# A change to a kernel

A Trainium2 kernel in raw Bass. Each change is traced through the code before it is run; then its result is given, and at the end why.

## The inputs

From the reference program:

~~~python
D_MODEL = 1024
BATCH = 1
SEQ = 512
DEPTH = 1
DEC_BATCH = 8
DEC_SEQ = 8
PAST_LEN = 4096
PAGE_SIZE = 128
D_MIX = D_MODEL
D_POOL = D_MIX // 2
D_CONV = D_MIX - D_POOL
POOL_WINDOWS = (2, 4, 8, 16)
N_POOL_GROUPS = len(POOL_WINDOWS)
POOL_GROUP = D_POOL // N_POOL_GROUPS
POOL_STATE = max(POOL_WINDOWS) - 1
CONV_HEADS = 8
CONV_HEAD_DIM = D_CONV // CONV_HEADS
CONV_W = 3
D_IN = D_POOL + 3 * D_CONV
N_EXPERT_GROUPS = 4
EXPERTS_PER_GROUP = 8
N_EXPERTS = N_EXPERT_GROUPS * EXPERTS_PER_GROUP
TOP_K_IN_GROUP = 2
D_EXPERT = D_MODEL // 2
DEEPNORM_ALPHA = (2.0 * DEPTH) ** 0.25
DEEPNORM_BETA = (8.0 * DEPTH) ** -0.25
LN_EPS = 1e-5
kernel_name = "hymba_pool_shortconv_hiermoe_step"
_drawn_inputs = setup_inputs
def setup_inputs(seed: int = 0) -> dict:
    key = jax.random.key(seed)
    ks = jax.random.split(key, 20)
    f32 = jnp.float32
    nrm = lambda k, shape, s: jax.random.normal(k, shape, f32) * s
    return {
        "x_prompt": nrm(ks[0], (BATCH, SEQ, D_MODEL), 1.0),
        "x_sample": nrm(ks[1], (DEC_BATCH, DEC_SEQ, D_MODEL), 1.0),
        "state_pool": nrm(ks[2], (DEC_BATCH, POOL_STATE, D_POOL), 1.0),
        "state_conv": nrm(ks[3], (DEC_BATCH, CONV_W - 1, D_CONV), 1.0),
        "w_in": nrm(ks[4], (D_MODEL, D_IN), D_MODEL ** -0.5),
        "w_pool_map": nrm(ks[5], (N_POOL_GROUPS, POOL_GROUP, POOL_GROUP), POOL_GROUP ** -0.5),
        "pool_scale": 1.0 + nrm(ks[6], (D_POOL,), 0.02),
        "conv_w": nrm(ks[7], (CONV_W, D_CONV), CONV_W ** -0.5),
        "w_out": nrm(ks[8], (D_MIX, D_MODEL), D_MIX ** -0.5 * DEEPNORM_BETA),
        "ln1_g": 1.0 + nrm(ks[9], (D_MODEL,), 0.02),
        "ln1_b": nrm(ks[10], (D_MODEL,), 0.02),
        "w_group": nrm(ks[11], (D_MODEL, N_EXPERT_GROUPS), D_MODEL ** -0.5),
        "b_group": nrm(ks[12], (N_EXPERT_GROUPS,), 0.01),
        "w_expert": nrm(ks[13], (D_MODEL, N_EXPERTS), D_MODEL ** -0.5),
        "b_expert": nrm(ks[14], (N_EXPERTS,), 0.01),
        "w1": nrm(ks[15], (N_EXPERTS, D_MODEL, D_EXPERT), D_MODEL ** -0.5),
        "w3": nrm(ks[16], (N_EXPERTS, D_MODEL, D_EXPERT), D_MODEL ** -0.5),
        "w2": nrm(ks[17], (N_EXPERTS, D_EXPERT, D_MODEL), D_EXPERT ** -0.5 * DEEPNORM_BETA),
        "ln2_g": 1.0 + nrm(ks[18], (D_MODEL,), 0.02),
        "ln2_b": nrm(ks[19], (D_MODEL,), 0.02),
    }
def setup_inputs(seed=0):
    import zlib
    import numpy as np
    out = dict(_drawn_inputs(seed))
    spreads = {}
    factors = {'pool_scale': 11.355, 'b_group': 8.0, 'b_expert': 22.51, 'ln2_g': 8.368, 'ln2_b': 8.213}
    for name, (base, spread) in spreads.items():
        noise = np.random.default_rng([zlib.crc32(name.encode()), seed]).standard_normal(out[name].shape)
        drawn = base * np.exp(spread * noise) if base else spread * noise
        out[name] = __import__('jax').numpy.asarray(drawn.astype(out[name].dtype))
    for name, factor in factors.items():
        out[name] = (out[name] * factor).astype(out[name].dtype)
    return out
~~~

## The kernel

This version passes the check below. Parts that the changes do not touch are left out, as marked.

~~~python
from contextlib import ExitStack
import concourse.bass as bass
from concourse import mybir
F32 = mybir.dt.float32
F32R = mybir.dt.float32r
BF16 = mybir.dt.bfloat16
I32 = mybir.dt.int32
ALU = mybir.AluOpType
ACT = mybir.ActivationFunctionType
AX = mybir.AxisListType
P = 128
D = 1024
KD = D // P
SEQ = 512
NB, NS = 8, 8
T = SEQ + NB * NS
HALF = T // 2
NT = 5
ROWS = [P, P, P, P, NB * NS]
# ... lines 20 to 28 left out
EG, EPG = 4, 8
E = EG * EPG
NR = EG + E
F = 512
KF = F // P
SLOTS = 64
XTILES = (2 * T) // SLOTS
TILES = E + XTILES
NQ = (T - 1) // SLOTS
ALPHA = 2.0 ** 0.25
# ... lines 39 to 45 stand in the diff
KH = KD // 2
B1, B3, BY, BHT = 0, 1, 2, 5
BX, BXT = (3, 6), (4, 7)
BASE = 16512
X_AT = BASE
BLOCKS_AT = X_AT + 4 * NT * D
# ... lines 52 to 57 stand in the diff
    ctx = ExitStack()
# ... lines 59 to 66 stand in the diff
        x_low = at("x_low", X_AT, NT, D, dt=F32R)
        blocks = at("blocks", BLOCKS_AT, 9, BLK)
# ... lines 69 to 84 left out
        io_flat = at("io", MIX_AT, 6 * D)[:, :]
        x_high = at("x_high", MIX_AT, NT, D, dt=F32R)
# ... lines 87 to 92 stand in the diff
            for size in shape[1:]:
                n *= size
            small[0] += (n + 31) // 32 * 32
            return nc.alloc_sbuf_tensor_at(name, shape, dt, offset=offset)
# ... lines 97 to 100 left out
        ye_mem = sb("ye", [P, 2, DH])
        ident = sb("ident", [P, P])
        before = sb("before", [P, P], BF16)
        ones = sb("ones", [P, P], BF16)
        iota = sb("iota", [P, SLOTS])
# ... lines 106 to 112 stand in the diff
        stats = sb("stats", [P, 2, 6])
        mv = sb("mv", [P, 2])
        rstd = sb("rstd", [P, NT, 2])
        std = sb("std", [P, 1])
# ... lines 117 to 131 stand in the diff
        b_router = ye_flat[:, DP + KD * NR:DP + KD * NR + NR]
        win_a = blocks[:, 7, :].rearrange("p (k c) -> p k c", k=KD)
# ... lines 134 to 152 left out
        counts = equal_flat[:, 0:HIST]
# ... lines 154 to 160 stand in the diff
                    n *= s
                a = next(a for a in areas if a[0] + n <= a[1])
# ... lines 163 to 170 left out
        take = router_memory()
# ... lines 172 to 175 left out
        past_cnt = take(E, NQ)
# ... lines 177 to 179 left out
        e_hot = take(NT, 2, EPG)
        top = take(4, NT)
# ... lines 182 to 198 stand in the diff
        win_loaded = [sem(f"win_loaded{c}") for c in range(1, 4)]
# ... lines 200 to 217 left out
        wout_is_high, wout_is_low = sem("wout_is_high"), sem("wout_is_low")
# ... lines 219 to 225 stand in the diff
        logits_done, logits_kept = sem("logits_done"), sem("logits_kept")
# ... lines 227 to 238 left out
        h1_done = sem("h1_done")
# ... lines 240 to 253 stand in the diff
                return 3 * i + {"w1": 0, "w3": 1, "w2": 2}[kind]
            return 6 * m + {"w1": 2 * i, "w3": 2 * i + 1, "w2": 4 + i}[kind]
        block = ctx.enter_context(nc.Block())
        def wait(eng, semaphore, value):
            if not (isinstance(value, int) and value == 0):
                eng.wait_ge(semaphore, value)
        turn_banks = [4, 5, 0, 1, 2, 3, 4, 5, 2, 3]
        def token_rows(tensor_prompt, tensor_sample, j):
            if j < NT - 1:
                return tensor_prompt[0, j * P:(j + 1) * P, :]
            return tensor_sample.rearrange("b s d -> (b s) d")
        @block.sync
        def _(sp):
# ... lines 267 to 292 left out
            def load_in(b, w, e):
                src = w[e] if isinstance(e, int) else w[bass.DynSlice(e, 1)].rearrange("e d f -> (e d) f")
                sp.dma_start(in_block(b).rearrange("p (g c) f -> p g c f", g=2),
                             src.rearrange("(g p c) f -> p g c f", g=2, c=KH)).then_inc(block_loaded[b], 16)
            def load_out(b, e):
# ... lines 298 to 303 stand in the diff
            sp.dma_start(win_b, win[:, :, DP:2 * DP]).then_inc(win_loaded[2], 16)
# ... lines 305 to 307 left out
            sp.dma_start(win_b, wout[:, :, 512:D]).then_inc(wout_loaded[1], 16)
# ... lines 309 to 315 left out
            sp.wait_ge(out_done, NT)
            load_in(6, w1, 2)
            load_in(7, w3, 2)
            sp.wait_ge(out_done, 2 * NT)
# ... lines 320 to 336 stand in the diff
                else:
                    load_out(b, 2 * m + i - 4)
            for n in range(RING, 6 * PAIRS):
                load_next(n)
# ... lines 341 to 374 stand in the diff
# ... lines 375 to 510 left out
            for i in range(NT):
                for j in range(i + 1):
                    mm = pe.matmul(ps[:, 5, i * E:(i + 1) * E], before[:, :] if j == i else ones[:, :], mask[:, j, :],
                                   start=(j == 0), stop=(j == i))
            mm.then_inc(pos_done, 1)
            for j in range(NT):
                mm = pe.matmul(ps[:, 6, 0:E], ones[:, :], mask[:, j, :], start=(j == 0), stop=(j == NT - 1))
            mm.then_inc(count_done, 1)
            def fetch_first(i, before_last=None):
# ... lines 520 to 525 stand in the diff
                    for g in range(2):
                        mm = pe.matmul(ps[64 * g:64 * g + 64, BX[0], :], hot_first[:, i, j, :],
                                       x_tok[:, j, g * DH:(g + 1) * DH], start=(j == 0), stop=(j == NT - 1))
                mm.then_inc(fetched, 1)
            def turn_first(i):
                pe.wait_ge(xe_kept, i + 1)
                v = xe[:, 0, :].rearrange("p (q c) -> p c q", c=KH)
# ... lines 533 to 540 stand in the diff
                            mm = pe.matmul(ps[:, BX[g], :], hot[:, j, :], x[:, j, g * DH:(g + 1) * DH],
                                           start=(j == 0 and x is x_high), stop=(j == NT - 1 and x is x_low))
                    mm.then_inc(fetched, 1)
                    if in_between and g == 0:
                        in_between()
# ... lines 546 to 552 left out
            def into_hidden(kind, b, loads, seq, i):
                done, bank = (h1_done, B1) if kind == "w1" else (h_done, B3)
                w = in_block(b)
                wait(pe, silu_ready if kind == "w1" else h_ready, seq)
                pe.wait_ge(block_loaded[b], loads)
                for k in range(KD):
                    x = xeT[:, k, i * SLOTS:(i + 1) * SLOTS]
                    for g in range(2):
                        mm = pe.matmul(ps[64 * g:64 * g + 64, bank, 0:FH], x, w[:, k, g * FH:(g + 1) * FH],
                                       start=(k == 0), stop=(k == KD - 1))
                mm.then_inc(done, 1)
            def turn_hidden(seq):
                pe.wait_ge(h_ready, seq + 1)
                wait(pe, hT_ready, seq)
                v = h_rows.rearrange("p (q c) -> p c q", c=2)
                for c in range(2):
                    mm = pe.transpose(ps[:, BHT, c * P:(c + 1) * P], v[:, c, :], ident[:, :])
                mm.then_inc(h_turned, 1)
# ... lines 571 to 582 left out
            def first_pair():
# ... lines 584 to 592 left out
                into_hidden("w1", 3, 16, 1, 1)
# ... lines 594 to 600 stand in the diff
                    n = load_of(kind, i, u)
                    return n % RING, rounds * 16 + 16 * (n // RING + 1)
# ... lines 603 to 607 left out
                turn_hidden(s)
# ... lines 609 to 635 stand in the diff
            n_more = pe.value_load(extra[0:1, XTILES:XTILES + 1], min_val=1, max_val=XTILES)
# ... lines 637 to 643 stand in the diff
        @block.scalar
        def _(act):
            def copy(out, in_, **kw):
                return nc.scalar.activation(out, in_, ACT.Copy, **kw)
# ... lines 648 to 752 left out
            def deviation(n, r, eps_):
                act.wait_ge(var_ready, n + 1)
                nc.scalar.activation(std[0:r, :], mv[0:r, 1:2], ACT.Sqrt, bias=eps_[0:r, :]).then_inc(std_ready, 1)
# ... lines 756 to 758 left out
            for j in range(NT):
# ... lines 760 to 766 stand in the diff
            act.wait_ge(diff_ready, 2)
            nc.scalar.activation(top[:, 3, :], top[:, 2, :], ACT.Exp).then_inc(exp_ready, 1)
            def silu_of(seq):
                wait(act, h_ready, seq)
                act.wait_ge(h1_done, seq + 1)
# ... lines 772 to 775 left out
            def keep_xeT_first(i):
                act.wait_ge(xe_turned, i + 1)
                for h in range(2):
                    last = copy(xeT[:, h * KH:(h + 1) * KH, i * SLOTS:(i + 1) * SLOTS],
                                ps[:, BXT[0], :].rearrange("p (c g s) -> p c g s", c=KH, g=2)[:, :, h, :])
                last.then_inc(xeT_ready, 1)
            def keep_xe(m):
                for g in range(2):
                    act.wait_ge(fetched, 2 * m + g + 1)
                    copy(xe[:, g, :], ps[:, BX[g], :]).then_inc(xe_kept, 1)
            def keep_xeT(m):
                for g in range(2):
# ... lines 788 to 840 stand in the diff
# ... lines 841 to 843 left out
            g.affine_select(out=ident[:, :], in_=ident[:, :], compare_op=ALU.not_equal, fill=1.0, base=0,
                            pattern=[[-1, P]], channel_multiplier=1).then_inc(consts_made, 1)
# ... lines 846 to 849 left out
            g.iota(counts, [[1, HIST]], base=1, channel_multiplier=0,
                   allow_small_or_imprecise_dtypes=True).then_inc(fills_made, 1)
# ... lines 852 to 855 left out
# ... lines 856 to 862 stand in the diff
            g.memset(tokval[64:P, NT - 1:NT], 0.0).then_inc(consts_made, 1)
            pool.wait_ge(consts_made, 2)
            for c in range(NG):
# ... lines 866 to 869 left out
                g.tensor_copy(vtail[:, c, HIST:VTAIL].rearrange("p (b t) -> p b t", b=NB),
                              v[:, PV:VEXT].rearrange("p (b t) -> p b t", b=NB)[:, :, NS:]).then_inc(vtail_kept, 1)
            for c in range(NG):
                pool.wait_ge(in_dve, c + 1)
                v = vext[c % 2]
# ... lines 875 to 911 stand in the diff
            steps = [0]
            deviations = [0]
            def settled(ins):
                steps[0] += 1
                ins.then_inc(step, 1)
                dve.wait_ge(step, steps[0])
# ... lines 918 to 1021 left out
            def deviation_of(row, r):
                v.bn_stats(stats[0:r, 0, :], row[:, 0:512])
                settled(v.bn_stats(stats[0:r, 1, :], row[:, 512:D]))
                settled(v.bn_aggr(mv[0:r, :], stats[0:r, :, :].rearrange("p a b -> p (a b)")))
                dve.sem_inc(var_ready, 1)
            def scale_of(r, scale):
                deviations[0] += 1
                dve.wait_ge(std_ready, deviations[0])
                settled(v.reciprocal(scale, std[0:r, :]))
# ... lines 1031 to 1040 left out
            def keep_logits(j):
                r = ROWS[j]
                dve.wait_ge(logits_done, j + 1)
                v.tensor_tensor(logits[0:r, j, :], ps[0:r, 6 + j % 2, 0:NR], b_router[0:r, :], ALU.add).then_inc(logits_kept, 1)
            for j in range(NT):
                residual(0, j).then_inc(out_kept, 1)
            dve.wait_ge(ln1_loaded, 32)
# ... lines 1048 to 1054 stand in the diff
            keep_logits(1)
# ... lines 1056 to 1112 left out
            def make_hot(m, last=False):
                wait(dve, fetched, 2 * m)
                for i in range(2):
                    match_slots(2 * m + i)
                    if not (last and i):
                        move_rel(2 * m + i)
                    sum_choices(2 * m + i, hot[:, :, i * SLOTS:(i + 1) * SLOTS])
# ... lines 1120 to 1148 left out
            v.tensor_scalar(rel[:, :], rel[:, :], -2.0 * SLOTS, None, ALU.add).then_inc(rel_moved, 1)
            v.tensor_tensor(hot_col, row(iota[:, :], A), col.unsqueeze(2).to_broadcast([P, A, SLOTS]), ALU.is_equal)
            settled(v.tensor_tensor(hot_tile, row(iota[:, 0:TILES], A),
# ... lines 1152 to 1160 stand in the diff
            settled(v.tensor_tensor(over[0:1], upto[0:1].unsqueeze(1).to_broadcast([1, XTILES, E]),
                                    iota[0:1, 0:XTILES].unsqueeze(2).to_broadcast([1, XTILES, E]), ALU.is_le))
            settled(v.tensor_reduce(over_n[0:1], over[0:1], AX.X, ALU.add))
# ... lines 1164 to 1175 stand in the diff
                dve.wait_ge(h_done, seq + 1)
                v.scalar_tensor_tensor(h_rows, silu, slot_gate[:, bass.DynSlice(seq, 1)], ps[:, B3, 0:FH],
                                       ALU.mult, ALU.mult).then_inc(h_ready, 1)
            def keep_hT(seq):
                dve.wait_ge(h_turned, seq + 1)
                v.tensor_copy(hT, ps[:, BHT, 0:2 * P].rearrange("p (c s) -> p c s", c=2)).then_inc(hT_ready, 1)
# ... lines 1182 to 1210 stand in the diff
                    dve.wait_ge(fetched, (i + PAIRS) * 2)
                    dve.wait_ge(rel_moved, i + E)
                    dve.wait_ge(hot_ready, i + (E + 1))
                    v.tensor_tensor(equal[:, :, :], iota[:, :].unsqueeze(1).to_broadcast([P, A, SLOTS]),
                                    rel[:, :].unsqueeze(2).to_broadcast([P, A, SLOTS]), ALU.is_equal).then_inc(matched, 1)
                    dve.wait_ge(matched, i + (E + 2))
                    v.tensor_scalar(rel[:, :], rel[:, :], -float(SLOTS), None, ALU.add).then_inc(rel_moved, 1)
# ... lines 1218 to 1238 stand in the diff
def kernel(**inputs):
# ... lines 1240 to 1253 left out
~~~

## The check

Each version is built for the chip and then run in the instruction-level simulator with its race detector on. The run must end, and the outputs must be finite and agree with the reference within bounds. A version can fail by a data race, a semaphore race, a deadlock, NaN or inf, wrong values, a read of memory that it has not written, or a refusal by the build. The simulator fills memory that was never written with NaN and refuses most reads of bytes that still belong to an earlier tile.

## Change 1, to the kernel above

~~~diff
--- before.py
+++ after.py
@@ -39,7 +39,9 @@
 EPS = 1e-5
 PAIR = 2 * SLOTS
 PAIRS = E // 2
-RING = 9
+RING = 8
+YR, ZR = 4, 4
+FAR = 8192.0
 BLK = KD * F
 FH = F // 2
 DH = D // 2
@@ -52,6 +54,7 @@
 MIX_AT = BLOCKS_AT + 4 * 9 * BLK
 HOT_AT = MIX_AT + 4 * NT * D
 SMALL_AT = HOT_AT + 4 * D
+END_AT = BLOCKS_AT + 4 * 8 * BLK
 def build(nc, x_prompt, x_sample, state_pool, state_conv, w_in, w_pool_map, pool_scale, conv_w, w_out,
           ln1_g, ln1_b, w_group, b_group, w_expert, b_expert, w1, w3, w2, ln2_g, ln2_b,
           y_prompt, y_sample, pool_prompt, conv_prompt, pool_sample, conv_sample):
@@ -59,8 +62,10 @@
     with ctx:
         def sem(name):
             return ctx.enter_context(nc.semaphore(name))
-        sums_dram = nc.dram_tensor("expert_sums", (T + SLOTS, D), F32).ap()
-        half_rows = sums_dram.rearrange("t (g d) -> (t g) d", g=2)
+        first_dram = nc.dram_tensor("first_outputs", (T, D), F32).ap()
+        first_rows = first_dram.rearrange("t (g d) -> (t g) d", g=2)
+        prompt_rows = y_prompt[0].rearrange("t (g d) -> (t g) d", g=2)
+        sample_rows = y_sample.rearrange("b s (g d) -> (b s g) d", g=2)
         def at(name, offset, *shape, dt=F32):
             return nc.alloc_sbuf_tensor_at(name, [P, *shape], dt, offset=offset)
         x_tok = at("x_tok", X_AT, NT, D)
@@ -87,6 +92,11 @@
         hot = at("hot", HOT_AT, NT, PAIR, dt=F32R)
         hot_first = at("hot_first", HOT_AT, 2, NT, SLOTS)
         silu = at("silu", HOT_AT + 4 * NT * PAIR, FH)[:, :]
+        final_row = at("final_row", HOT_AT + 4 * NT * PAIR + 4 * FH, TILES, dt=I32)
+        sample_row = at("sample_row", HOT_AT + 4 * NT * PAIR + 4 * FH + 224, TILES, dt=I32)
+        prev_mem = at("prev", END_AT, ZR, DH)
+        ln2 = at("ln2", END_AT + 4 * ZR * DH, 2, DH)
+        ye_more = at("ye_more", END_AT + 4 * (ZR + 2) * DH, 2, DH)
         small = [SMALL_AT]
         def sb(name, shape, dt=F32):
             offset, n = small[0], {F32: 4, I32: 4, BF16: 2}[dt]
@@ -106,7 +116,7 @@
         rev = sb("rev", [P, EPG])
         edges = sb("edges", [P, NQ])
         tokval = sb("tokval", [P, NT])
-        pad_row = sb("pad_row", [P, 1])
+        row_shift = sb("row_shift", [P, 1])
         half_of = sb("half_of", [P, 1])
         chan = sb("chan", [P, NG, 4])
         logits = sb("logits", [P, NT, NR])
@@ -117,15 +127,17 @@
         eps = sb("eps", [P, 2])
         gates = sb("gates", [P, NT, 2])
         rel = sb("rel", [P, 2 * NT])
-        slot_row = sb("slot_row", [P, TILES], I32)
+        first_row = sb("first_row", [P, TILES], I32)
         slot_gate = sb("slot_gate", [P, TILES])
-        scatter_idx = sb("scatter_idx", [P, 1], I32)
+        slot_first = sb("slot_first", [P, TILES])
         extra = sb("extra", [1, XTILES + 1], I32)
         def in_block(b):
             return blocks[:, b, :].rearrange("p (k f) -> p k f", k=KD)
         def out_block(b):
             return blocks[:, b, :].rearrange("p (k d) -> p k d", k=KF)
-        ye = [ye_mem[:, u, :] for u in range(2)]
+        ye = [ye_mem[:, u, :] for u in range(2)] + [ye_more[:, u, :] for u in range(2)]
+        prev = [prev_mem[:, w, :] for w in range(ZR)]
+        row_idx = [rstd[:, j, :].bitcast(I32) for j in (3, 4)]
         ye_flat = ye_mem[:, :, :].rearrange("p a b -> p (a b)")
         w_map = ye_flat[:, 0:NG * P].rearrange("p (g e) -> p g e", g=NG)
         w_router = ye_flat[:, DP:DP + KD * NR].rearrange("p (k c) -> p k c", k=KD)
@@ -154,7 +166,7 @@
         xe = ln1[:, 0, :].rearrange("p (g d) -> p g d", g=2)
         xeT = ln1[:, 1, :].rearrange("p (k s) -> p k s", k=KD)
         def router_memory():
-            areas = [[2734, NT * D]]
+            areas = [[3216, NT * D]]
             def take(*shape):
                 n = 1
                 for s in shape:
@@ -182,17 +194,12 @@
         best = take(NT)
         lift = take(NT)
         cnt, further, upto, first = take(E), take(E), take(E), take(E)
-        pos, quot, base, expert, tile_no, col = [take(NT * 2) for _ in range(6)]
+        pos, quot, base, expert, tile_no, col, later = [take(NT * 2) for _ in range(7)]
         hot_col = io_flat[:, 0:640].rearrange("p (a c) -> p a c", a=10)
         hot_tile = io_flat[:, 640:640 + 10 * TILES].rearrange("p (a c) -> p a c", a=10)
-        slot_val = io_flat[:, 1140:1140 + 20 * TILES].rearrange("p (a b c) -> p a b c", a=10, b=2)
-        over = io_flat[:, 2140:2140 + XTILES * E].rearrange("p (a e) -> p a e", a=XTILES)
+        slot_val = io_flat[:, 1140:1140 + 30 * TILES].rearrange("p (a b c) -> p a b c", a=10, b=3)
+        over = io_flat[:, 2640:2640 + XTILES * E].rearrange("p (a e) -> p a e", a=XTILES)
         over_n = take(XTILES)
-        SHARED = 2
-        head = blocks[:, 0:3, :].rearrange("p a b -> p (a b)")
-        total = head[:, 0:NT * D].rearrange("p (j d) -> p j d", j=NT)
-        normed = head[:, NT * D:NT * 2 * D].rearrange("p (j d) -> p j d", j=NT)
-        ln2 = head[:, NT * 2 * D:NT * 2 * D + 2 * D].rearrange("p (a d) -> p a d", a=2)
         ps = ctx.enter_context(nc.psum_tensor("ps", [P, 8, 512], F32))
         x_loaded = [sem(f"x_loaded{j}") for j in range(NT)]
         value_loaded = [sem(f"value_loaded{c}") for c in range(NG)]
@@ -219,7 +226,7 @@
         tail_turned, tail_kept = sem("tail_turned"), sem("tail_kept")
         tail_stored = sem("tail_stored")
         out_done, out_kept = sem("out_done"), sem("out_kept")
-        x1_ready, x1_stored = sem("x1_ready"), sem("x1_stored")
+        x1_ready = sem("x1_ready")
         var_ready, std_ready = sem("var_ready"), sem("std_ready")
         x1_turned = sem("x1_turned")
         x1T_ready = sem("x1T_ready")
@@ -240,14 +247,18 @@
         h_done, silu_ready, h_ready = sem("h_done"), sem("silu_ready"), sem("h_ready")
         h_turned, hT_ready = sem("h_turned"), sem("hT_ready")
         y_done, y_kept = sem("y_done"), sem("y_kept")
-        index_ready, issued = sem("index_ready"), sem("issued")
-        scattered = sem("scattered")
+        y_filled = sem("y_filled")
+        first_cleared, first_stored = sem("first_cleared"), sem("first_stored")
+        prev_cleared = sem("prev_cleared")
+        prev_loaded = [sem(f"prev_loaded{w}") for w in range(ZR)]
+        prev_added = sem("prev_added")
+        final_ready = sem("final_ready")
+        final_stored = [sem(f"final_stored{w}") for w in range(ZR)]
         ln2_loaded = sem("ln2_loaded")
-        total_loaded = [sem(f"total_loaded{j}") for j in range(NT)]
-        bias_ready, centred = sem("bias_ready"), sem("centred")
-        gained = sem("gained")
-        dve_out, pool_out = sem("dve_out"), sem("pool_out")
-        out_stored = sem("out_stored")
+        index_ready = sem("index_ready")
+        more_loaded, more_stored = sem("more_loaded"), sem("more_stored")
+        more_step, more_seen = sem("more_step"), sem("more_seen")
+        issued = sem("issued")
         step = sem("step")
         def load_of(kind, i, m):
             if isinstance(m, int) and m == 0:
@@ -298,6 +309,8 @@
                 src = w2[e] if isinstance(e, int) else w2[bass.DynSlice(e, 1)].rearrange("e f d -> (e f) d")
                 sp.dma_start(out_block(b).rearrange("p (g c) d -> p g c d", g=2),
                              src.rearrange("(g p c) d -> p g c d", g=2, c=KF // 2)).then_inc(block_loaded[b], 16)
+            for j in range(NT):
+                sp.dma_start(first_dram[j * P:j * P + ROWS[j], :], token_rows(x_prompt, x_sample, j)).then_inc(first_cleared, 16)
             sp.wait_ge(w_low, 4)
             sp.dma_start(win_a, win[:, :, 3 * DP:4 * DP]).then_inc(win_loaded[1], 16)
             sp.wait_ge(w_low, 8)
@@ -320,17 +333,21 @@
             load_in(0, w1, 0)
             load_in(3, w1, 1)
             load_in(4, w3, 1)
-            load_in(8, w1, 3)
-            def load_next(n):
-                b = n % RING
-                freed = n - RING
-                m, i = freed // 6, freed % 6
+            for g in range(2):
+                half = slice(g * DH, (g + 1) * DH)
+                sp.dma_start(ln2[64 * g:64 * g + 64, 0, :], ln2_g[half].partition_broadcast(SLOTS)).then_inc(ln2_loaded, 16)
+                sp.dma_start(ln2[64 * g:64 * g + 64, 1, :], ln2_b[half].partition_broadcast(SLOTS)).then_inc(ln2_loaded, 16)
+            def block_free(n):
+                m, i = (n - RING) // 6, (n - RING) % 6
                 if m == 0:
                     sp.wait_ge((h1_done, h_done, y_done)[i % 3], i // 3 + 1)
                 elif i < 4:
                     sp.wait_ge((h1_done, h_done)[i % 2], 2 * m + i // 2 + 1)
                 else:
                     sp.wait_ge(y_done, 2 * m + i - 3)
+            def load_next(n):
+                b = n % RING
+                block_free(n)
                 m, i = n // 6, n % 6
                 if i < 4:
                     load_in(b, (w1, w3)[i % 2], 2 * m + i // 2)
@@ -341,34 +358,19 @@
             sp.wait_ge(extra_ready, 1)
             n_more = sp.value_load(extra[0:1, XTILES:XTILES + 1], min_val=1, max_val=XTILES)
             e = sp.value_load(extra[0:1, 0:1], min_val=0, max_val=E - 1)
-            sp.wait_ge(h_done, E - 2)
-            load_in(6, w1, e)
-            sp.wait_ge(y_done, E - 3)
-            load_in(7, w3, e)
-            sp.wait_ge(y_done, E - 2)
-            load_out(8, e)
+            block_free(6 * PAIRS)
+            load_in(0, w1, e)
+            block_free(6 * PAIRS + 1)
+            load_in(1, w3, e)
+            block_free(6 * PAIRS + 2)
+            load_out(2, e)
             with sp.If(n_more > 1):
                 with sp.Fori(1, n_more) as v:
                     sp.wait_ge(y_done, v + E)
                     e = sp.value_load(extra[0:1, bass.DynSlice(v, 1)], min_val=0, max_val=E - 1)
-                    load_in(6, w1, e)
-                    load_in(7, w3, e)
-                    load_out(8, e)
-            sp.wait_ge(h1_done, E)
-            sp.dma_start(ln2[:, 0, :], ln2_g.partition_broadcast(P)).then_inc(ln2_loaded, 16)
-            sp.dma_start(ln2[:, 1, :], ln2_b.partition_broadcast(P)).then_inc(ln2_loaded, 16)
-            sp.wait_ge(y_done, E)
-            sp.wait_ge(scattered, n_more * 16 + 16 * E)
-            for j in range(NT):
-                r = ROWS[j]
-                sp.dma_start(total[0:r, j], sums_dram[j * P:j * P + r]).then_inc(total_loaded[j], 16)
-            for j in (0, 2, 1, 3, 4):
-                if j < SHARED:
-                    sp.wait_ge(pool_out, j + 1)
-                else:
-                    sp.wait_ge(dve_out, j - SHARED + 1)
-                sp.dma_start(token_rows(y_prompt, y_sample, j), normed[0:ROWS[j], j, :]).then_inc(out_stored, 16)
-            sp.wait_ge(out_stored, 16 * NT)
+                    load_in(0, w1, e)
+                    load_in(1, w3, e)
+                    load_out(2, e)
         @block.tensor
         def _(pe):
             x_view = x_tok[:, :, :].rearrange("p j (q k) -> p j k q", k=KD)
@@ -520,6 +522,7 @@
                 pe.wait_ge(hot_ready, i + 1)
                 if i:
                     pe.wait_ge(xe_kept, i)
+                    pe.wait_ge(y_filled, i)
                 for j in range(NT):
                     if before_last and j == NT - 1:
                         before_last()
@@ -533,8 +536,9 @@
                 for c in range(KH):
                     mm = pe.transpose(ps[:, BXT[0], c * P:(c + 1) * P], v[:, c, :], ident[:, :])
                 mm.then_inc(xe_turned, 1)
-            def fetch_pair(m, hot_due, in_between=None):
+            def fetch_pair(m, hot_due, filled, in_between=None):
                 pe.wait_ge(hot_ready, hot_due)
+                pe.wait_ge(y_filled, filled)
                 for g in range(2):
                     for j in range(NT):
                         for x in (x_high, x_low):
@@ -594,7 +598,7 @@
                 into_hidden("w3", 4, 16, 1, 1)
                 pe.wait_ge(x_low_ready, NT)
                 pe.wait_ge(table_ready, 1)
-                fetch_pair(1, 4, lambda: turn_hidden(1))
+                fetch_pair(1, 4, 2, lambda: turn_hidden(1))
                 down(5, 16, 1, lambda: turn_pair(1))
             def pair(m, u, rounds):
                 def where(kind, i):
@@ -609,27 +613,29 @@
                 into_hidden("w3", *where("w3", 1), s + 1, 1)
                 down(*where("w2", 0), s)
                 turn_hidden(s + 1)
-                fetch_pair(m + 1, 2 * m + 4)
+                fetch_pair(m + 1, 2 * m + 4, 2 * m + 2)
                 down(*where("w2", 1), s + 1, lambda: turn_pair(m + 1))
             def extra_tile(v):
                 s = E + v
-                into_hidden("w1", 6, 16 * (v + 11), s, 0)
-                into_hidden("w3", 7, 16 * (v + 11), s, 0)
+                into_hidden("w1", 0, 16 * (v + 13), s, 0)
+                into_hidden("w3", 1, 16 * (v + 13), s, 0)
                 turn_hidden(s)
-                down(8, 16 * (v + 11), s)
+                down(2, 16 * (v + 13), s)
             def token_table():
                 pe.wait_ge(table_rhs_ready, 1)
                 for a in range(2 * NT):
                     for g in range(2):
-                        mm = pe.matmul(ps[64 * g:64 * g + 64, 7, 0:2 * TILES], hot_col[:, a, :],
+                        mm = pe.matmul(ps[64 * g:64 * g + 64, 7, 0:3 * TILES], hot_col[:, a, :],
                                        slot_val[:, a, :, :].rearrange("p b c -> p (b c)"), start=(a == 0),
                                        stop=(a == 2 * NT - 1))
                 mm.then_inc(table_done, 1)
             keep_warm(12)
             first_pair()
-            with pe.Fori(0, PAIRS // 3) as n:
-                for u in (1, 2, 3):
-                    pair(n * 3 + u, u, n * 2)
+            with pe.Fori(0, 3) as n:
+                for u in (1, 2, 3, 4):
+                    pair(n * 4 + u, u, n * 3)
+            for m in (13, 14, 15):
+                pair(m, m, 0)
             pe.wait_ge(xeT_ready, 2 * PAIRS + 2)
             extra_tile(0)
             pe.wait_ge(extra_ready, 1)
@@ -637,7 +643,7 @@
             with pe.If(n_more > 1):
                 with pe.Fori(1, n_more) as v:
                     m = v + PAIRS
-                    fetch_pair(m, v + (2 * PAIRS + 2))
+                    fetch_pair(m, v + (2 * PAIRS + 2), v + E)
                     turn_pair(m)
                     pe.wait_ge(xeT_ready, 2 * m + 2)
                     extra_tile(v)
@@ -760,7 +766,6 @@
                 if j + 1 < NT:
                     deviation(j + 1, ROWS[j + 1], eps[:, 0:1])
                 act.wait_ge(x1_ready, j + 1)
-                act.dma_start(sums_dram[j * P:(j + 1) * P, :], x_tok[:, j, :]).then_inc(x1_stored, 16)
                 keep_x1T(j)
             act.wait_ge(diff_ready, 1)
             nc.scalar.activation(g_exp, g_tmp, ACT.Exp).then_inc(exp_ready, 1)
@@ -788,53 +793,72 @@
                     act.wait_ge(xe_turned, 2 * m + g + 1)
                     copy(xeT[:, g * KH:(g + 1) * KH, :],
                          ps[:, BXT[g], :].rearrange("p (c s) -> p c s", c=KH)).then_inc(xeT_ready, 1)
-            def keep_y(u, seq):
-                wait(act, scattered, (seq - 1) * 16 if not isinstance(seq, int) or seq > 1 else 0)
-                act.wait_ge(y_done, seq + 1)
-                copy(ye[u], ps[:, BY, :]).then_inc(y_kept, 1)
+            def fill_first():
+                copy(ye[0], ps[:, BX[0], :]).then_inc(y_filled, 1)
+            def fill_second():
+                nc.scalar.activation(ye[1], ps[:, BX[0], :], ACT.Identity, scale=slot_first[:, 1:2]).then_inc(y_filled, 1)
+            def fill_y(u, i, t):
+                for g in range(2):
+                    half = slice(64 * g, 64 * g + 64)
+                    last = nc.scalar.activation(ye[u][half, :], ps[64 * i:64 * i + 64, BX[g], :], ACT.Identity,
+                                                scale=slot_first[64 * i:64 * i + 64, bass.DynSlice(t, 1)])
+                last.then_inc(y_filled, 1)
+            def y_free(t):
+                if t >= YR:
+                    act.wait_ge(first_stored, 16 * (t - YR + 1))
+                    wait(act, prev_added, t - YR)
             def high_of_x1(j):
                 copy(x_high[:, j, :], x_tok[:, j, :]).then_inc(x_high_ready, 1)
+            def spread(t):
+                act.wait_ge(var_ready, t + NT)
+                nc.scalar.activation(std[:, :], rstd[:, 1, 1:2], ACT.Sqrt, bias=eps[:, 1:2]).then_inc(std_ready, 1)
+            def fill_pair(m):
+                for i in range(2):
+                    y_free(2 * m + i)
+                    fill_y((2 * m + i) % YR, i, 2 * m + i)
             def pair(m):
                 s = 2 * m
                 silu_of(s)
                 silu_of(s + 1)
-                keep_y(0, s)
+                spread(s - 1)
                 keep_xe(m + 1)
                 keep_xeT(m + 1)
-                keep_y(1, s + 1)
+                if m + 1 < PAIRS:
+                    fill_pair(m + 1)
+                else:
+                    y_free(E)
+                    fill_y(E % YR, 0, E)
+                spread(s)
             keep_xe_first(0)
+            fill_first()
             keep_xeT_first(0)
             silu_of(0)
             act.wait_ge(table_ready, 1)
             for j in range(NT):
                 high_of_x1(j)
             keep_xe_first(1)
+            fill_second()
             keep_xeT_first(1)
-            keep_y(0, 0)
             silu_of(1)
             keep_xe(1)
             keep_xeT(1)
-            keep_y(1, 1)
-            with act.Fori(1, PAIRS) as m:
+            fill_pair(1)
+            for m in range(1, PAIRS):
                 pair(m)
             silu_of(E)
-            keep_y(0, E)
+            spread(E - 1)
+            spread(E)
             act.wait_ge(extra_ready, 1)
             n_more = act.value_load(extra[0:1, XTILES:XTILES + 1], min_val=1, max_val=XTILES)
             with act.If(n_more > 1):
                 with act.Fori(1, n_more) as v:
                     keep_xe(v + PAIRS)
                     keep_xeT(v + PAIRS)
+                    act.wait_ge(first_stored, (v + E) * 16)
+                    act.wait_ge(prev_added, v + (E - 1))
+                    fill_y(1, 0, v + E)
                     silu_of(v + E)
-                    act.wait_ge(scattered, (v + E) * 16)
-                    keep_y(1, v + E)
-            for j in range(NT):
-                r = ROWS[j]
-                deviation(NT + j, r, eps[:, 1:2])
-                if j < SHARED:
-                    act.wait_ge(bias_ready, j + 1)
-                    nc.scalar.activation(normed[0:r, j, :], total[0:r, j, :], ACT.Identity, bias=rstd[0:r, j, 1:2],
-                                         scale=rstd[0:r, j, 0:1]).then_inc(centred, 1)
+                    spread(v + E)
         @block.gpsimd
         def _(pool):
             g = nc.gpsimd
@@ -856,7 +880,6 @@
             g.iota(iota[:, :], [[1, SLOTS]], base=0, channel_multiplier=0, allow_small_or_imprecise_dtypes=True)
             g.iota(rev[:, :], [[-1, EPG]], base=EPG, channel_multiplier=0, allow_small_or_imprecise_dtypes=True)
             g.iota(edges[:, :], [[SLOTS, NQ]], base=SLOTS, channel_multiplier=0, allow_small_or_imprecise_dtypes=True)
-            g.iota(pad_row[:, :], [[0, 1]], base=T + 1, channel_multiplier=1, allow_small_or_imprecise_dtypes=True)
             g.iota(tokval[:, :], [[P, NT]], base=1, channel_multiplier=1,
                    allow_small_or_imprecise_dtypes=True).then_inc(fills_made, 1)
             pool.wait_ge(fills_made, 4)
@@ -875,37 +898,74 @@
                 g.tensor_copy(utail[:, c, 0:CHIST], v[:, PU - CHIST:PU])
                 g.tensor_copy(utail[:, c, CHIST:UTAIL].rearrange("p (b t) -> p b t", b=NB),
                               v[:, PU:UEXT].rearrange("p (b t) -> p b t", b=NB)[:, :, NS:]).then_inc(utail_kept, 1)
-            def add_outputs(u, seq):
-                wait(pool, scattered, seq * 16)
-                g.tensor_copy(scatter_idx[:, :], slot_row[:, bass.DynSlice(seq, 1)]).then_inc(index_ready, 1)
-                pool.wait_ge(index_ready, seq + 1)
-                pool.wait_ge(y_kept, seq + 1)
-                pool.sem_inc(issued, 1)
-                g.indirect_dma_start(out=half_rows[:, :],
-                                     out_offset=bass.IndirectOffsetOnAxis(ap=scatter_idx[:, 0:1], axis=0),
-                                     in_=ye[u], in_offset=None, bounds_check=last_row,
-                                     oob_is_err=True, compute_op=ALU.add).then_inc(scattered, 16)
-            last_row = pool.to_reg(2 * (T + SLOTS) - 1)
+            def rows_at(idx):
+                return bass.IndirectOffsetOnAxis(ap=idx, axis=0)
+            def store_first(u, idx):
+                return g.indirect_dma_start(out=first_rows[:, :], out_offset=rows_at(idx), in_=ye[u], in_offset=None,
+                                            bounds_check=last_row, oob_is_err=False)
+            def load_prev(w, idx):
+                return g.indirect_dma_start(out=prev[w], out_offset=None, in_=first_rows[:, :], in_offset=rows_at(idx),
+                                            bounds_check=last_row, oob_is_err=False)
+            def send_prompt(w, idx):
+                return g.indirect_dma_start(out=prompt_rows[:, :], out_offset=rows_at(idx), in_=prev[w], in_offset=None,
+                                            bounds_check=last_prompt_row, oob_is_err=False)
+            def send_sample(w, idx):
+                return g.indirect_dma_start(out=sample_rows[:, :], out_offset=rows_at(idx), in_=prev[w], in_offset=None,
+                                            bounds_check=last_sample_row, oob_is_err=False)
+            def store(t):
+                pool.wait_ge(y_kept, t + 1)
+                store_first(t % YR, first_row[:, t:t + 1]).then_inc(first_stored, 16)
+            def load(t):
+                w = (t - 1) % ZR
+                pool.wait_ge(first_stored, 16 * t)
+                wait(pool, final_stored[w], 32 * ((t - 1) // ZR))
+                load_prev(w, final_row[:, t:t + 1]).then_inc(prev_loaded[w], 16)
+            def send(t):
+                w = (t - 1) % ZR
+                pool.wait_ge(final_ready, t)
+                send_prompt(w, final_row[:, t:t + 1]).then_inc(final_stored[w], 16)
+                send_sample(w, sample_row[:, t:t + 1]).then_inc(final_stored[w], 16)
+            last_row = pool.to_reg(2 * T - 1)
+            last_prompt_row = pool.to_reg(2 * SEQ - 1)
+            last_sample_row = pool.to_reg(2 * NB * NS - 1)
+            pool.wait_ge(out_done, 2 * NT)
+            g.memset(prev_mem[:, :, :], 0.0).then_inc(prev_cleared, 1)
             pool.wait_ge(table_ready, 1)
-            pool.wait_ge(x1_stored, 16 * NT)
-            for seq in range(2):
-                add_outputs(seq, seq)
-            with pool.Fori(1, PAIRS) as m:
-                for u in range(2):
-                    add_outputs(u, 2 * m + u)
-            add_outputs(0, E)
+            pool.wait_ge(prev_cleared, 1)
+            pool.wait_ge(first_cleared, 16 * NT)
+            store(0)
+            load(1)
+            store(1)
+            load(2)
+            for t in range(2, E):
+                store(t)
+                send(t - 1)
+                load(t + 1)
+            send(E - 1)
+            send(E)
+            store(E)
             pool.wait_ge(extra_ready, 1)
             n_more = pool.value_load(extra[0:1, XTILES:XTILES + 1], min_val=1, max_val=XTILES)
+            for w in range(ZR):
+                pool.wait_ge(final_stored[w], 32 * (E // ZR))
             with pool.If(n_more > 1):
                 with pool.Fori(1, n_more) as v:
-                    add_outputs(1, v + E)
-            pool.wait_ge(ln2_loaded, 32)
-            for j in range(SHARED):
-                row = normed[0:ROWS[j], j, :]
-                pool.wait_ge(centred, j + 1)
-                g.tensor_tensor(row, row, ln2[0:ROWS[j], 0, :], ALU.mult).then_inc(gained, 1)
-                pool.wait_ge(gained, j + 1)
-                g.tensor_tensor(row, row, ln2[0:ROWS[j], 1, :], ALU.add).then_inc(pool_out, 1)
+                    g.tensor_copy(row_idx[0][:, 0:1], first_row[:, bass.DynSlice(v + E, 1)]).then_inc(index_ready, 1)
+                    g.tensor_copy(row_idx[0][:, 1:2], final_row[:, bass.DynSlice(v + E, 1)]).then_inc(index_ready, 1)
+                    g.tensor_copy(row_idx[1][:, 0:1], sample_row[:, bass.DynSlice(v + E, 1)]).then_inc(index_ready, 1)
+                    pool.wait_ge(index_ready, v * 3)
+                    pool.wait_ge(first_stored, (v + E) * 16)
+                    pool.sem_inc(issued, 1)
+                    load_prev(0, row_idx[0][:, 1:2]).then_inc(more_loaded, 16)
+                    pool.wait_ge(y_kept, v + (E + 1))
+                    pool.sem_inc(issued, 1)
+                    store_first(1, row_idx[0][:, 0:1]).then_inc(first_stored, 16)
+                    pool.wait_ge(final_ready, v + E)
+                    pool.sem_inc(issued, 1)
+                    send_prompt(0, row_idx[0][:, 1:2]).then_inc(more_stored, 16)
+                    send_sample(0, row_idx[1][:, 0:1]).then_inc(more_stored, 16)
+                    pool.wait_ge(more_stored, v * 32)
+                    pool.wait_ge(first_stored, (v + (E + 1)) * 16)
         @block.vector
         def _(dve):
             v = nc.vector
@@ -1048,7 +1108,7 @@
             dve.wait_ge(router_loaded, 64)
             dve.wait_ge(consts_made, 2)
             settled(v.tensor_scalar(half_of[:, :], tokval[:, 0:1], float(SLOTS + 1), None, ALU.is_ge))
-            v.scalar_tensor_tensor(pad_row[:, :], half_of[:, :], -float(SLOTS), pad_row[:, :], ALU.mult, ALU.add)
+            v.tensor_scalar(row_shift[:, :], half_of[:, :], -2.0, None, ALU.add)
             for j in range(4):
                 norm1(j)
             keep_logits(0)
@@ -1152,9 +1212,19 @@
                                     tile_no.unsqueeze(2).to_broadcast([P, A, TILES]), ALU.is_equal))
             hot4 = hot_tile.rearrange("p (n k) c -> p n k c", k=2)
             val5 = slot_val.rearrange("p (n k) b c -> p n k b c", k=2)
+            seq_no = tile_no.rearrange("p (n k) -> p n k", k=2)
+            after = later.rearrange("p (n k) -> p n k", k=2)
+            for k in range(2):
+                last = v.tensor_tensor(after[:, :, k], seq_no[:, :, k], seq_no[:, :, 1 - k], ALU.is_gt)
+            settled(last)
+            for k in range(2):
+                last = v.tensor_tensor(after[:, :, k], after[:, :, k], tokval[:, :], ALU.mult)
+            settled(last)
             for k in range(2):
                 v.tensor_tensor(val5[:, :, k, 0, :], hot4[:, :, k, :],
                                 tokval[:, :].unsqueeze(2).to_broadcast([P, NT, TILES]), ALU.mult)
+                v.tensor_tensor(val5[:, :, k, 2, :], hot4[:, :, k, :],
+                                after[:, :, k].unsqueeze(2).to_broadcast([P, NT, TILES]), ALU.mult)
                 last = v.tensor_tensor(val5[:, :, k, 1, :], hot4[:, :, k, :],
                                        gates[:, :, k].unsqueeze(2).to_broadcast([P, NT, TILES]), ALU.mult)
             last.then_inc(table_rhs_ready, 1)
@@ -1164,12 +1234,19 @@
             v.tensor_scalar(extra[0:1, 0:XTILES], over_n[0:1], float(E - 1), None, ALU.min)
             v.tensor_scalar(extra[0:1, XTILES:XTILES + 1], upto[0:1, E - 1:E], 1.0, None, ALU.max).then_inc(extra_ready, 1)
             dve.wait_ge(table_done, 1)
-            token = ps[:, 7, 0:TILES]
-            empty = past_cnt.rearrange("p e q -> p (e q)")[:, 0:TILES]
+            token, again = ps[:, 7, 0:TILES], ps[:, 7, 2 * TILES:3 * TILES]
+            none, line, far = [past_cnt.rearrange("p e q -> p (e q)")[:, i * TILES:(i + 1) * TILES] for i in range(3)]
             v.tensor_copy(slot_gate[:, :], ps[:, 7, TILES:2 * TILES])
-            settled(v.tensor_scalar(empty, token, 0.0, pad_row[:, :], ALU.is_equal, ALU.mult))
-            settled(v.scalar_tensor_tensor(empty, token, -1.0, empty, ALU.add, ALU.add))
-            settled(v.tensor_scalar(slot_row[:, :], empty, 2.0, half_of[:, :], ALU.mult, ALU.add))
+            v.tensor_scalar(slot_first[:, :], again, 0.0, None, ALU.is_equal)
+            v.tensor_copy(line, token)
+            settled(v.tensor_scalar(far, again, 2.0, row_shift[:, :], ALU.mult, ALU.add))
+            settled(v.scalar_tensor_tensor(far, slot_first[:, :], FAR, far, ALU.mult, ALU.add))
+            settled(v.tensor_tensor(none, line, again, ALU.is_equal))
+            v.tensor_copy(final_row[:, :], far)
+            settled(v.tensor_scalar(line, line, 2.0, row_shift[:, :], ALU.mult, ALU.add))
+            settled(v.scalar_tensor_tensor(first_row[:, :], none, FAR, line, ALU.mult, ALU.add))
+            settled(v.tensor_scalar(none, far, float(2 * SEQ), FAR, ALU.is_lt, ALU.mult))
+            settled(v.scalar_tensor_tensor(sample_row[:, :], far, -float(2 * SEQ), none, ALU.add, ALU.add))
             dve.sem_inc(table_ready, 1)
             def products(seq):
                 dve.wait_ge(silu_ready, seq + 1)
@@ -1182,29 +1259,63 @@
             def low_of_x1(j):
                 dve.wait_ge(x_high_ready, j + 1)
                 v.tensor_tensor(x_low[:, j, :], x_tok[:, j, :], x_high[:, j, :], ALU.subtract).then_inc(x_low_ready, 1)
+            def add_y(u, seq):
+                dve.wait_ge(y_filled, seq + 1)
+                dve.wait_ge(y_done, seq + 1)
+                v.tensor_tensor(ye[u], ye[u], ps[:, BY, :], ALU.add).then_inc(y_kept, 1)
+            own, other, both_of, gap = mv[:, :], rstd[:, 0, :], rstd[:, 1, :], rstd[:, 2, :]
+            def finish(t, u, w, in_order):
+                dve.wait_ge(y_kept, t + 1)
+                in_order(v.tensor_tensor(prev[w], prev[w], ye[u], ALU.add))
+                dve.sem_inc(prev_added, 1)
+                in_order(v.bn_stats(stats[:, 0, :], prev[w]))
+                in_order(v.bn_aggr(own, stats[:, 0, :]))
+                v.tensor_copy(other[0:64, :], own[64:128, :])
+                in_order(v.tensor_copy(other[64:128, :], own[0:64, :]))
+                v.tensor_tensor(both_of, own, other, ALU.add)
+                in_order(v.tensor_tensor(gap, own, other, ALU.subtract))
+                in_order(v.scalar_tensor_tensor(gap[:, 0:1], gap[:, 0:1], 0.25, gap[:, 0:1], ALU.mult, ALU.mult))
+                v.tensor_scalar(gap[:, 1:2], both_of[:, 0:1], 0.5, None, ALU.mult)
+                in_order(v.scalar_tensor_tensor(both_of[:, 1:2], both_of[:, 1:2], 0.5, gap[:, 0:1], ALU.mult, ALU.add))
+                dve.sem_inc(var_ready, 1)
+                v.scalar_tensor_tensor(prev[w], prev[w], gap[:, 1:2], ln2[:, 0, :], ALU.subtract, ALU.mult)
+                dve.wait_ge(std_ready, t + NT)
+                in_order(v.reciprocal(gap[:, 0:1], std[:, :]))
+                v.scalar_tensor_tensor(prev[w], prev[w], gap[:, 0:1], ln2[:, 1, :], ALU.mult, ALU.add).then_inc(final_ready, 1)
+            def final(t):
+                w = (t - 1) % ZR
+                dve.wait_ge(prev_loaded[w], 16 * ((t - 1) // ZR + 1))
+                if t == 1:
+                    dve.wait_ge(ln2_loaded, 64)
+                finish(t, t % YR, w, settled)
             products(0)
             keep_hT(0)
             make_hot(1)
-            dve.wait_ge(x1_stored, 16 * NT)
+            add_y(0, 0)
             for j in range(NT):
                 low_of_x1(j)
             products(1)
             keep_hT(1)
             make_hot(2)
-            with dve.Fori(1, PAIRS - 2) as m:
-                for i in range(2):
-                    products(2 * m + i)
-                    keep_hT(2 * m + i)
-                make_hot(m + 2)
-            for i in range(2):
-                products(2 * PAIRS - 4 + i)
-                keep_hT(2 * PAIRS - 4 + i)
-            make_hot(PAIRS, True)
-            for i in range(2):
-                products(2 * PAIRS - 2 + i)
-                keep_hT(2 * PAIRS - 2 + i)
+            add_y(1, 1)
+            for m in range(1, PAIRS):
+                products(2 * m)
+                keep_hT(2 * m)
+                final(2 * m - 1)
+                products(2 * m + 1)
+                add_y(2 * m % YR, 2 * m)
+                keep_hT(2 * m + 1)
+                if m < PAIRS - 2:
+                    make_hot(m + 2)
+                elif m == PAIRS - 2:
+                    make_hot(PAIRS, True)
+                final(2 * m)
+                add_y((2 * m + 1) % YR, 2 * m + 1)
             products(E)
             keep_hT(E)
+            final(E - 1)
+            add_y(E % YR, E)
+            final(E)
             n_more = dve.value_load(extra[0:1, XTILES:XTILES + 1], min_val=1, max_val=XTILES)
             with dve.If(n_more > 1):
                 with dve.Fori(1, n_more) as i:
@@ -1218,21 +1329,15 @@
                     v.tensor_tensor(hot[:, :, 0:SLOTS], both[:, :, 0, :], both[:, :, 1, :], ALU.add).then_inc(hot_ready, 1)
                     products(i + E)
                     keep_hT(i + E)
-            for j in range(NT):
-                r, row_j = ROWS[j], total[0:ROWS[j], j, :]
-                scale, bias = rstd[0:r, j, 0:1], rstd[0:r, j, 1:2]
-                dve.wait_ge(total_loaded[j], 16)
-                deviation_of(row_j, r)
-                if j < SHARED:
-                    scale_of(r, scale)
-                    v.scalar_tensor_tensor(bias, mv[0:r, 0:1], -1.0, scale, ALU.mult, ALU.mult).then_inc(bias_ready, 1)
-                else:
-                    if j == SHARED:
-                        dve.wait_ge(ln2_loaded, 32)
-                    v.scalar_tensor_tensor(row_j, row_j, mv[0:r, 0:1], ln2[0:r, 0, :], ALU.subtract, ALU.mult)
-                    scale_of(r, scale)
-                    v.scalar_tensor_tensor(normed[0:r, j, :], row_j, scale, ln2[0:r, 1, :], ALU.mult,
-                                           ALU.add).then_inc(dve_out, 1)
+                    add_y(1, i + E)
+                    dve.wait_ge(more_loaded, i * 16)
+                    count = [0]
+                    def in_order(ins):
+                        count[0] += 1
+                        ins.then_inc(more_step, 1)
+                        dve.wait_ge(more_step, i * 8 + (count[0] - 8))
+                        dve.sem_inc(more_seen, 1)
+                    finish(i + E, 1, 0, in_order)
 _INS = ["x_prompt", "x_sample", "state_pool", "state_conv", "w_in", "w_pool_map", "pool_scale", "conv_w", "w_out",
         "ln1_g", "ln1_b", "w_group", "b_group", "w_expert", "b_expert", "w1", "w3", "w2", "ln2_g", "ln2_b"]
 _OUTS = [(1, SEQ, D), (NB, NS, D), (1, HIST, DP), (1, CHIST, DP), (NB, HIST, DP), (NB, CHIST, DP)]
~~~

### Trace

1. Hunks in order.
 - Constants: RING 9 to 8, new YR, ZR, FAR, and END_AT at block 8.
 - DRAM: `sums_dram` becomes `first_dram`, with row views of both outputs.
 - SBUF: `final_row` and `sample_row` behind `silu`; `prev`, `ln2`, `ye_more` at END_AT; `pad_row` to `row_shift`, `scatter_idx` to `slot_first`; `row_idx` in `rstd` rows 3 and 4.
 - Router: area start 2734 to 3216, `later` added, `slot_val` has three fields, `over` moves, the `head` views go.
 - Semaphores: new sets for fill, store, load and send.
 - sync: fills `first_dram` with the input rows, loads ln2 early, gains `block_free`, loses the tail.
 - tensor: waits on `y_filled`, new ring arithmetic, 3*TILES columns in bank 7.
 - scalar: `fill_y` and `spread` replace `keep_y`; loop unrolled.
 - gpsimd: store, load and send replace the accumulating scatter.
 - vector: index table, `add_y`, `finish`; the final norm moves into the tile loop.

2. Space. BLK is 4096 words. At END_AT: prev 4*512, ln2 2*512, ye_more 2*512, together 4096 words, exactly block 8. In the hot area: 640 + 256 words = 3584 bytes, final_row 200 bytes, sample_row from 3808 to 4008, under 4096. Router scratch: slot_val 1140 to 2640, over 576 words to 3216, and takes begin at 3216. The takes are partly left out, so whether 1904 words suffice cannot be summed; the printed ones (among them past_cnt 256, e_hot 80, four E vectors 128, seven tens 70) are small. The small area grows by 192 bytes; its total is not printed in full.

3. Does anything still use block 8 when the new tenants arrive? `load_in(8, w1, 3)` is gone. The memset waits `pool.wait_ge(out_done, 2 * NT)`, and the ln2 loads follow the same sync wait that guarded the old load of block 8. The first `ye_more` write is fill_y for t=2, after `fetched` 4, later on PE than out_done. The guard that served block 8 before covers all three tenants.

4. Ring. Load 8 is pair 1's w1 for i=1; it goes to block 0 after `block_free(8)`, freed 0, h1_done 1. Four pairs are 24 loads, three rounds of 8, and PE uses `pair(n * 4 + u, u, n * 3)`: n=2, u=4 gives m=12. Pairs 13 to 15 use m directly. Each block gets 12 loads through n=95, so extra tile 0 needs 16*13, as written. Freed loads 88, 89, 90 give y_done 29, y_done 30, h1_done 31: blocks 0, 1, 2. The counts agree.

5. Index table. `row_shift` is half - 2, so `line` = 2*token + half, token being zero based. A slot that is the token's later one has again == token, so `none`=1 and first_row lies near 8192, beyond 1151. An earlier slot has again=0 and stores. An empty slot has both zero: first_row is 8190 or 8191, final_row the same. For sample tokens final_row is 1024 to 1151, beyond 1023 for the prompt, and sample_row is 0 to 127; prompt rows give r + 7168, skipped. No index is negative. A token's two experts differ, so its tiles differ and exactly one is later. Each dependent DVE step follows a `settled`, and no operation takes two PSUM inputs: `none` compares SBUF `line` with PSUM `again`. The Trainium skill's VectorE page says the drain alone does not make a same-engine read safe; these waits supply what it asks.

6. Fill layout. The first tiles sit as (half, slot) on partitions, so `fill_first` copies straight; tile 0 can never be a later tile, hence no scale. Pair tiles sit as (tile, slot), and fill_y moves partitions 64i to 64g with the scale on the input's partitions, starts 0 or 64. `slot_first` is in both halves since the table matmul runs for both g. PE waits `y_filled` i, 2, then 2m+2 before rewriting banks 3 and 6, so ACT reads are finished.

7. ye reuse. For t=5, `y_free` waits first_stored 32 (store 1 landed) and prev_added 1 (final 1 read ye[1]). t=32 waits 16*29 and 28. Both readers are covered. w_map and b_router lived in ye, but their readers precede the routing that leads to `fetched`.

8. Could unrolled DVE, ACT and Pool deadlock? Take m=1. DVE: products(2), keep_hT(2), final(1). final(1) needs load(1), issued after store(0), which needs y_kept 1. Its `std_ready` 6 comes from spread(1), after silu_of(3), which needs h_ready 3 from products(2). Then products(3), add_y(2) with y_filled 3 from fill_pair(1). make_hot(3) waits fetched 6, fetch_pair(2), which needs y_filled 4 and hot_ready 6; both are ready. final(2) needs load(2) and spread(2); spread(2) follows fill_pair(2), whose t=5 wait needs prev_added 1, already given. m=8 shifts the numbers by 14. At m=15, fill t=32 needs prev_added 28; then final(31), add_y(32), final(32) meet spread(31) and spread(32). Pool's send(32) needs final_ready 32, which does not need store(32). No cycle.

9. The first pair: add_y(0, 0) now precedes products(1). The old ACT order put `keep_y(0, 0)` before silu_of(1), so y_done 1 cannot require silu of tile 1. Part of PE's first_pair is left out, but that order already fixes it.

10. Norm arithmetic. Variance is half the sum of the two variances plus a quarter of the squared mean difference; gap and both_of compute that, and halves are exchanged by single-input copies. var_ready t+5 pairs with the five of norm1. `std` is rewritten only after the next var_ready, behind the settled reciprocal. in_order is called eight times, matching `i * 8 + (count[0] - 8)`.

11. prev and skipped rows. The gather leaves skipped rows at the memset zero or an older finite norm; eps keeps the root positive, and those rows are not sent. load(5) waits final_stored[0] 32, both sends of tile 1. All 32 tiles give 8 per slot, 256, waited before the extra loop and end.

12. DRAM in flight. store(t) can run beside load(t), and send(t) beside send(t-1). The DMA page gives no order between DMAs short of a completion wait. Do bytes overlap? load(t) reads rows whose first tile is below t, all landed by `first_stored` 16*t; store(t) writes rows whose first tile is t. Sends write each token once. The bytes are disjoint; only a detector that counts whole tensors for indirect accesses would object, which the printed lines do not decide. first_stored has one store in flight at each wait, as load(t+1) follows each of stores 0 to 31 and the extra loop waits for every store.

13. Extra loop, v=1: load waits 33*16; fill waits 33*16 and prev_added 32; PE waits y_filled 33; index_ready 3. Ends wait more_stored 32 and first_stored 34*16. Consistent.

14. Removed x1_stored: the DMA reader of x_tok is gone, and make_hot(1) waits fetched 2 before `low_of_x1` overwrites it. Closed.

15. No certain fault was found. The riskiest new access is `load_prev` beside the next `store_first` on `first_rows`, closed by `pool.wait_ge(first_stored, 16 * t)` plus disjoint rows. The forecast is a pass, with a whole-tensor race report as the main residual risk, then space in the unprinted takes.

Verdict before the run: it passes the check (chance of passing: 66 in 100).

### Result

The version passed the check. It also gave the right result on a Trainium2 chip.

## Why change 1 passed

A near version failed with a data race:

~~~text
RaceCondition: Single-core race (core 0)
WRITE(io_62) without proper synchronization with prior op READ(io_62) which is DVE instruction #250, but this WRITE is only synchronized with DVE instructions through #249.
Prior Instruction I-4598 : DVE TensorScalarPtr wait:S[step]>=114 out=[dt.int32@first_row_95_set:[[50, 128], [1, 50]]] in=[dt.float32@io_62_set+4096:[[6144, 128], [1, 50]], 8192, dt.float32@io_62_set+4146:[[6144, 128], [1, 50]]] op0=AluOpType.mult reverse0=False op1=AluOpType.add reverse1=False apply_transpose=False is_tensor_scalar_addr=False is_scalar_tensor_tensor=True is_tensor_tensor_scan=False negate_second_output=False 
[cut]
~~~

From that version to this one (the hunks that bear on the fault; 7 others are left out):

~~~diff
--- before.py
+++ after.py
@@ -1238,5 +1245,5 @@
             v.tensor_copy(final_row[:, :], far)
             settled(v.tensor_scalar(line, line, 2.0, row_shift[:, :], ALU.mult, ALU.add))
-            v.scalar_tensor_tensor(first_row[:, :], none, FAR, line, ALU.mult, ALU.add)
+            settled(v.scalar_tensor_tensor(first_row[:, :], none, FAR, line, ALU.mult, ALU.add))
             settled(v.tensor_scalar(none, far, float(2 * SEQ), FAR, ALU.is_lt, ALU.mult))
             settled(v.scalar_tensor_tensor(sample_row[:, :], far, -float(2 * SEQ), none, ALU.add, ALU.add))
~~~

The index table reuses scratch. `none` feeds `first_row` and is then overwritten by `v.tensor_scalar(none, far, float(2 * SEQ), FAR, ALU.is_lt, ALU.mult)`. The line that keeps this right is `settled(v.scalar_tensor_tensor(first_row[:, :], none, FAR, line, ALU.mult, ALU.add))`: it increments `step` and makes the Vector queue wait for that count before the overwrite.

The near version issued the same instruction without `settled`. Its message names the prior reader: it writes `first_row`, and takes `io` at 4096 (`none`) and 4146 (`line`), 50 elements apart, the width of TILES. It says the later WRITE is synchronized only through #249, while the reader is #250. The printed part does not show the writer; it is likely the next line, the overwrite of `none`.

The deciding rule is drawn from the message: an overwrite by one Vector compute instruction of what an earlier one reads needs a wait or an explicit drain covering the earlier reader. The Trainium skill's VectorE page measures the read-after-write case. The near version on a chip: not run.

In the DRAM path, `pool.wait_ge(first_stored, 16 * t)` makes each gather follow the stores it needs, and `store(t)` writes rows disjoint from those `load(t)` uses.

The trace in hindsight. Step 5 decided it: "Each dependent DVE step follows a `settled`" covers the line the near version lacked, though the step argued from read-after-write and never singled out the overwrite of `none`. The recounts hold: offsets 2640 and 3216, 13 loads for block 0, eight `in_order` calls, `first_stored` 32 at t=5. Step 2 rested on takes left out, step 9 partly on an unseen `first_pair`. The pass settles that the scratch fits, and step 12's doubt about whole-tensor race reports on indirect DMAs.

To carry over. When index scratch is reused in a run of Vector instructions, check each overwrite against its last reader as well as each read against its writer, and find the wait that covers that reader.
